# A change to a kernel

A Trainium2 kernel in Tile. Each change is traced through the code before it is run; then its result is given, and at the end why.

## The inputs

From the reference program:

~~~python
D_MODEL = 1024
BATCH = 1
SEQ = 512
DEPTH = 2
RET_HEADS = 4
RET_QK_W = D_MODEL // 2
RET_V_W = D_MODEL
RET_QK_DIM = RET_QK_W // RET_HEADS
RET_V_DIM = RET_V_W // RET_HEADS
RET_CHUNK = 128
ROPE_BASE = 10000.0
SB_HEADS = 8
SB_W = D_MODEL // 2
SB_HEAD_DIM = SB_W // SB_HEADS
SB_BLOCK = 128
SSM_W = D_MODEL // 2
SSM_GROUP = 16
SSM_GROUPS = SSM_W // SSM_GROUP
SSM_STATE = 64
DT_MIN = 1e-3
DT_MAX = 1e-1
EPS = 1e-6
IN_SIZES = (RET_QK_W, RET_QK_W, RET_V_W, RET_V_W,
            SB_W, SB_W, SB_W, SB_W,
            SSM_W, SSM_W,
            D_MODEL, D_MODEL, D_MODEL)
IN_W = sum(IN_SIZES)
kernel_name = "hybrid_retention_stickbreak_s5_gated"
F32 = jnp.float32
_drawn_inputs = setup_inputs
def setup_inputs(seed: int = 0) -> dict:
    key = jax.random.key(seed)
    ks = jax.random.split(key, 24)
    L = DEPTH
    def nrm(k, shape, std):
        return jax.random.normal(k, shape, F32) * std
    def gain(k, shape):
        return 1.0 + 0.05 * jax.random.normal(k, shape, F32)
    n_idx = jnp.arange(SSM_STATE, dtype=F32)
    a_re = -0.5 + 0.01 * jax.random.normal(ks[8], (L, SSM_GROUPS, SSM_STATE), F32)
    a_im = math.pi * n_idx + 0.01 * jax.random.normal(ks[9], (L, SSM_GROUPS, SSM_STATE), F32)
    log_dt = jax.random.uniform(ks[10], (L, SSM_GROUPS), F32, math.log(DT_MIN), math.log(DT_MAX))
    return {
        "x": jax.random.normal(ks[0], (BATCH, SEQ, D_MODEL), F32),
        "norm_g": gain(ks[1], (L, D_MODEL)),
        "w_in": nrm(ks[2], (L, D_MODEL, IN_W), D_MODEL ** -0.5),
        "ret_q_norm": gain(ks[3], (L, RET_QK_DIM)),
        "ret_k_norm": gain(ks[4], (L, RET_QK_DIM)),
        "ret_out_norm": gain(ks[5], (L, RET_V_W)),
        "sb_q_norm": gain(ks[6], (L, SB_HEAD_DIM)),
        "sb_k_norm": gain(ks[7], (L, SB_HEAD_DIM)),
        "ssm_a_re": a_re,
        "ssm_a_im": a_im,
        "ssm_log_dt": log_dt,
        "ssm_b_re": nrm(ks[11], (L, SSM_GROUPS, SSM_STATE, SSM_GROUP), (2 * SSM_GROUP) ** -0.5),
        "ssm_b_im": nrm(ks[12], (L, SSM_GROUPS, SSM_STATE, SSM_GROUP), (2 * SSM_GROUP) ** -0.5),
        "ssm_c_re": nrm(ks[13], (L, SSM_GROUPS, SSM_GROUP, SSM_STATE), SSM_STATE ** -0.5),
        "ssm_c_im": nrm(ks[14], (L, SSM_GROUPS, SSM_GROUP, SSM_STATE), SSM_STATE ** -0.5),
        "ssm_d": nrm(ks[15], (L, SSM_W), 1.0),
        "ssm_w_glu": nrm(ks[16], (L, SSM_W, SSM_W), SSM_W ** -0.5),
        "ssm_b_glu": nrm(ks[17], (L, SSM_W), 0.01),
        "proj_a": nrm(ks[18], (L, RET_V_W, D_MODEL), RET_V_W ** -0.5),
        "proj_b": nrm(ks[19], (L, SB_W, D_MODEL), SB_W ** -0.5),
        "proj_c": nrm(ks[20], (L, SSM_W, D_MODEL), SSM_W ** -0.5),
        "w_out": nrm(ks[21], (L, D_MODEL, D_MODEL), D_MODEL ** -0.5),
    }
def setup_inputs(seed=0):
    import zlib
    import numpy as np
    out = dict(_drawn_inputs(seed))
    spreads = {}
    factors = {'ret_q_norm': 2.697,
     'sb_q_norm': 8.0,
     'sb_k_norm': 7.893,
     'ssm_a_re': 64.0,
     'ssm_a_im': 34.568,
     'ssm_log_dt': 35.36,
     'ssm_b_re': 49.016,
     'ssm_b_im': 48.352,
     'ssm_c_re': 48.824,
     'ssm_c_im': 49.096,
     'ssm_b_glu': 61.674}
    for name, (base, spread) in spreads.items():
        noise = np.random.default_rng([zlib.crc32(name.encode()), seed]).standard_normal(out[name].shape)
        drawn = base * np.exp(spread * noise) if base else spread * noise
        out[name] = __import__('jax').numpy.asarray(drawn.astype(out[name].dtype))
    for name, factor in factors.items():
        out[name] = (out[name] * factor).astype(out[name].dtype)
    return out
~~~

## The kernel

This version passes the check below. Parts that the changes do not touch are left out, as marked.

~~~python
import math
from contextlib import ExitStack
import numpy as np
import concourse.bass as bass
from concourse import mybir
from concourse._compat import with_exitstack
from concourse.masks import make_identity
F32 = mybir.dt.float32
F32R = mybir.dt.float32r
BF16 = mybir.dt.bfloat16
AF = mybir.ActivationFunctionType
ALU = mybir.AluOpType
PSUM = bass.MemoryType.PSUM
P = 128
L = 2
S = 512
D = 1024
NT = 4
EPS = 1e-6
NU = 98
RET_H = 4
SSM_GROUPS = 32
ORDER_TEXT = (
# ... lines 24 to 27 left out
K = dict(
# ... lines 29 to 34 left out
W_TILES, W_BUFS, RAW_BUFS, B_BUFS = K["nw"], K["w"], K["raw"], K["b"]
G_SHARE, V_SHARE = K["g"], K["v"]
SIZES = dict(rq=512, rk=512, rv=1024, rz=1024, sq=512, sk=512, sv=512, sz=512, cu=512, cz=512, ga=1024, gb=1024, gc=1024)
COL = {}
# ... lines 39 to 42 left out
COUNT = dict(sz=4, cz=4, gb=8, pb=4, gc=8, glu=2, pc=4, ga=8, rz=8, pa=8)
BY_TOKEN = "sq sk sv cu rq rk rv0 rv1 out0 out1".split()
ORDER = [
    n + (f":{i}" if n not in BY_TOKEN else "")
    for part in ORDER_TEXT.split()
    for n, r in [(part.split(":") + ["0-"])[:2]]
    for i in ([0] if n in BY_TOKEN else range(int(r.split("-")[0]), int(r.split("-")[1] or COUNT[n] - 1) + 1))
]
PAR = {}
NPAR = 0
# ... lines 53 to 58 left out
CST = {}
NCST = 0
# ... lines 61 to 63 left out
def _tm(w, c0):
    a = w[:, c0 : c0 + 512].reshape(4, 2, P, 512)
    return a.transpose(0, 2, 1, 3).reshape(4, P, 1024)
def _cm(w, c0):
    return w[:, c0 : c0 + 128].reshape(8, P, 128).transpose(1, 0, 2).reshape(1, P, 1024)
def _cm2(w, c0):
    return w[:, c0 : c0 + 256].reshape(4, P, 2, 128).transpose(1, 2, 0, 3).reshape(1, P, 1024)
def _layout(i):
    f = np.float32
    W = np.empty((L, NU, P, 1024), f)
    for l in range(L):
        wi, pa, pb, pc, wg, wo = (i[n][l] for n in ("w_in", "proj_a", "proj_b", "proj_c", "ssm_w_glu", "w_out"))
        parts = []
        for item in ORDER:
# ... lines 78 to 87 left out
            elif n == "pa":
                parts += [_cm(pa, 128 * m)]
            else:
                parts += [_cm(wi, COL[n] + 128 * m)]
        n = 0
# ... lines 93 to 98 left out
    for l in range(L):
        def put(n, a):
            c, s = PAR[n]
            par[l, :, c : c + s] = a
        def pg(a):
            a = np.swapaxes(a, 0, 1).reshape(64, -1)
            return np.concatenate([a, a])
        put("rqg", i["ret_q_norm"][l][None])
        put("rkg", i["ret_k_norm"][l][None])
        put("sqg", np.tile(i["sb_q_norm"][l], 2)[:, None])
        put("skg", np.tile(i["sb_k_norm"][l], 2)[:, None])
# ... lines 110 to 124 left out
    def put(n, a):
        o, s = CST[n]
        c[:, o : o + s] = np.asarray(a, f).reshape(P, s)
# ... lines 128 to 145 left out
def trunk(ctx: ExitStack, tc, x_in, w_in, par_in, bc_in, ng_in, cst_in, rope_in, out):
    nc = tc.nc
    load = {"V": 0.0, "G": 0.0, "T": 0.0}
    def counted(f, engine, each):
        def g(*a, **k):
            o = k["out"] if "out" in k else a[0]
            load[engine] += 0.07 * (engine != "T") + each * math.prod(o.shape[1:])
            return f(*a, **k)
        return g
    TT = counted(nc.vector.tensor_tensor, "V", 1.04e-3)
    TS = counted(nc.vector.tensor_scalar, "V", 1.04e-3)
    STT = counted(nc.vector.scalar_tensor_tensor, "V", 1.2e-3)
    GT, GS = counted(nc.gpsimd.tensor_tensor, "G", 2.2e-3), counted(nc.gpsimd.tensor_scalar, "G", 1.2e-3)
    ACT = nc.scalar.activation
    MM = counted(nc.tensor.matmul, "T", 0.42e-3)
    const = ctx.enter_context(tc.tile_pool(name="const", bufs=1))
    wp = ctx.enter_context(tc.tile_pool(name="wp", bufs=W_TILES))
    bp = ctx.enter_context(tc.tile_pool(name="bp", bufs=B_BUFS))
    sp = ctx.enter_context(tc.tile_pool(name="sp", bufs=8))
    dp = ctx.enter_context(tc.tile_pool(name="dp", bufs=1, space=bass.MemoryType.DRAM))
    ps_mm = ctx.enter_context(tc.tile_pool(name="ps_mm", bufs=3, space=PSUM))
    ps_sm = ctx.enter_context(tc.tile_pool(name="ps_sm", bufs=5, space=PSUM))
    def bt(name, dt=F32, shape=(P, 512)):
        return bp.tile(list(shape), dt, tag="b", name=name)
    def st(name, n):
        return sp.tile([P, n], F32, tag="s", name=name, padded_shape=[P, 64])
    def pmm():
        return ps_mm.tile([P, 512], F32, tag="mm", name="mm")
    def psm(name):
        return ps_sm.tile([P, 512], F32, tag="sm", name=name)
    cst = const.tile([P, NCST], F32, name="cst")
    ident = const.tile([P, P], F32, name="ident")
    identb = const.tile([P, P], BF16, name="identb")
    negm = const.tile([P, P], BF16, name="negm")
    const.tile([P, 152], F32, name="fill")
    hh = const.tile([P, 8, S], F32R, name="hh")
    hl = const.tile([P, 8, S], F32R, name="hl")
    mhalf = const.tile([P, 32], F32, name="mhalf")
    zero1 = const.tile([P, 1], F32, name="zero1")
    const.tile([P, 104], F32, name="fill2")
    x1 = dp.tile([S, D], F32, name="x1")
    def C(n):
        o, s = CST[n]
        return cst[:, o : o + s]
# ... lines 190 to 201 left out
    def spawn(gen, slot, front=False):
        q = due.setdefault(slot, [])
        q.insert(0, gen) if front else q.append(gen)
    def advance(gen, late):
        d = next(gen, None)
        if d == 0:
            late.append(gen)
        elif d:
            spawn(gen, now[0] + d)
    def then(gen):
        spawn(gen, now[0] + 1, True)
    def rsqrt_mean(out_, ssum, n, eps, cols):
        t = st("ms", cols)
        GS(out=t, in0=ssum, scalar1=1.0 / n, scalar2=eps, op0=ALU.mult, op1=ALU.add)
        GT(out=out_, in0=t, in1=mhalf[:, :cols], op=ALU.pow)
    def split(src, name, shape=(P, 512)):
        h = bt(name + "h", F32R, shape)
        l = bt(name + "l", F32R, shape)
        ACT(h, src, AF.Copy)
        TT(out=l, in0=src, in1=h.bitcast(F32), op=ALU.subtract)
        return h, l
    def packed(src, name, op=TT):
        t = bt(name, F32R)
        ACT(t[:, 0:256], src, AF.Copy)
        op(out=t[:, 256:512], in0=src, in1=t[:, 0:256].bitcast(F32), op=ALU.subtract)
        return t
    class Weights:
        def __init__(self):
            self.loaded = self.made = self.taken = self.free = 0
            self.raw, self.units = [], []
        def room(self, n):
            return 2 * (self.made - self.free) + len(self.raw) + n <= W_TILES
        def load(self, n=L * NU):
            while self.loaded < n and len(self.raw) < RAW_BUFS and self.room(1):
                u = self.loaded
                raw = wp.tile([P, 1024], F32, tag="w", name="raw")
                nc.sync.dma_start(out=raw, in_=w_in[u // NU, u % NU])
                self.raw.append(raw)
                self.loaded += 1
        def make(self):
            if not self.raw:
                self.load()
            raw = self.raw[0]
            wh = wp.tile([P, 1024], F32R, tag="w", name="wh")
            wl = wp.tile([P, 1024], F32R, tag="w", name="wl")
            ACT(wh, raw, AF.Copy)
            TT(out=wl, in0=raw, in1=wh.bitcast(F32), op=ALU.subtract)
            self.units.append((wh, wl))
            self.raw.pop(0)
            self.made += 1
        def fill(self):
            while self.made < min(self.free + W_BUFS, L * NU) and self.room(2):
                self.make()
                self.load()
            self.load()
        def take(self):
            if not self.units:
                self.make()
            return self.units.pop(0)
    W = Weights()
    between = []
    def three(ps, a, b, first, last):
        MM(ps, a[0], b[0], start=first, stop=False)
        MM(ps, a[0], b[1], start=False, stop=False)
        MM(ps, a[1], b[0], start=False, stop=last)
    def hblock(k, t):
        return hh[:, k, t * P : t * P + P], hl[:, k, t * P : t * P + P]
    def hstride(k, t):
        return hh[:, k, t : S : 4], hl[:, k, t : S : 4]
    def hrhs(k):
        return hh[:, k, :], hl[:, k, :]
    def token_major(lhs, evac):
        units = []
        def piece(t):
# ... lines 276 to 278 left out
            for k in range(8):
                if k == 4 and between:
                    between.pop()()
                w = units[k // 2]
# ... lines 283 to 288 left out
    def channel_major(w, rhs, nk, off=0):
        ps = pmm()
        for k in range(nk):
            sl = slice(off + 128 * k, off + 128 * k + 128)
            three(ps, (w[0][:, sl], w[1][:, sl]), rhs(k), k == 0, k == nk - 1)
        return ps
    freed = []
    def channel_piece(evac, rhs, nk, n, pair=None):
        if nk == 4:
            if n % 2 == 0:
                pair[:] = [W.take()]
            ps = channel_major(pair[0], rhs, 4, 512 * (n % 2))
            if n % 2:
                freed.append(1)
        else:
            ps = channel_major(W.take(), rhs, 8)
            freed.append(1)
        then(evac(n, ps))
    def transposed(src):
        pt = psm("T4")
        for i in range(4):
            nc.tensor.transpose(pt[:, i * P : i * P + P], src[:, i * P : i * P + P], ident)
        return pt
    def sum_square(xc, ss, c):
        xn = bt("xn")
        ACT(xn, xc, AF.Square, accum_out=ss[:, c : c + 1])
        return xn
    def normalise(t, xh, xn, ss, gB):
        rs = st("rs", 1)
        GT(out=ss[:, 0:1], in0=ss[:, 0:1], in1=ss[:, 1:2], op=ALU.add)
        rsqrt_mean(rs, ss[:, 0:1], D, EPS, 1)
        yield K["n1"]
        for g in range(2):
            STT(out=xn[g], in0=xh[g], scalar=rs, in1=gB[g], op0=ALU.mult, op1=ALU.mult)
        yield K["n2"]
        pts = [transposed(xn[g]) for g in range(2)]
        yield 0
        for g in range(2):
            p3 = pts[g].rearrange("p (q t) -> p q t", q=4)
            dh = hh[:, 4 * g : 4 * g + 4, t * P : t * P + P]
            dl = hl[:, 4 * g : 4 * g + 4, t * P : t * P + P]
            ACT(dh, p3, AF.Copy)
            TT(out=dl, in0=p3, in1=dh.bitcast(F32), op=ALU.subtract)
    def load_gain(l, q=nc.scalar):
        gB = [bt("gB0"), bt("gB1")]
        for c in range(2):
            q.dma_start(out=gB[c], in_=ng_in[l, 512 * c : 512 * c + 512].partition_broadcast(P))
        return gB
    def first_x():
# ... lines 338 to 340 left out
        def spread_gain():
            for c in range(2):
                pg = psm("gain")
                nc.tensor.matmul(pg, ones, rows[c], start=True, stop=True)
                gB.append(bt(f"gB{c}"))
                nc.vector.tensor_copy(out=gB[c], in_=pg)
        def load(t):
            for c in range(2):
                nc.sync.dma_start(out=xs[t][c], in_=x_in[t * P : t * P + P, 512 * c : 512 * c + 512])
# ... lines 350 to 356 left out
        def block(t):
            ss = st("ss", 2)
            xn = [sum_square(xs[t][c], ss, c) for c in range(2)]
            yield from normalise(t, xs[t], xn, ss, gB)
# ... lines 361 to 372 left out
        def second():
            next(b[1])
            next(b[1], None)
        between.append(second)
        next(b[2])
        spawn(b[2], 0)
# ... lines 379 to 382 left out
    for l in range(L):
        pl = const.tile([P, NPAR], F32, name=f"par{l}")
        nc.scalar.dma_start(out=pl, in_=par_in[l])
        pars.append(pl)
    G = SSM_GROUPS
    NS = L * G
    kt = {}
    def kc(n, cols=NS):
        kt[n] = const.tile([P, cols], F32, name=n)
        return kt[n]
    scratch = []
    def ks(n):
        i = len(scratch) % 9
        scratch.append(bt("scratch") if i == 0 else n)
        if i == 0:
            scratch.append(n)
            i = 1
        return scratch[len(scratch) - 1 - i][:, NS * (i - 1) : NS * i]
    def small(n):
        return st(n, NS)
# ... lines 403 to 405 left out
    Y = [kc(n, NS * 9).rearrange("p (g e) -> p g e", e=9) for n in ("y_re", "y_im")]
    fine = [kc(n, NS * 8).rearrange("p (g b) -> p g b", b=8) for n in ("fr", "fi")]
    coar = [kc(n, NS * 8).rearrange("p (g b) -> p g b", b=8) for n in ("cr", "ci")]
    def cmul(o_re, o_im, a_re, a_im, b_re, b_im, tmp, eng=None):
        e = TT if eng is None else eng
        t1, t2, t3 = tmp
        e(out=t1, in0=a_re, in1=b_re, op=ALU.mult)
        e(out=t2, in0=a_im, in1=b_im, op=ALU.mult)
        e(out=t3, in0=a_re, in1=b_im, op=ALU.mult)
        e(out=o_re, in0=t1, in1=t2, op=ALU.subtract)
        e(out=t1, in0=a_im, in1=b_re, op=ALU.mult)
        e(out=o_im, in0=t3, in1=t1, op=ALU.add)
    def tables():
        for l in range(L):
            for n, dst in (("are", are), ("aim", aim), ("ldt", dt_)):
                o, s = PAR[n]
                nc.gpsimd.tensor_copy(out=dst[:, G * l : G * l + G], in_=pars[l][:, o : o + s])
        mag, th, kk = ks("mag"), ks("th"), ks("kk")
        ACT(dt_, dt_, AF.Exp)
# ... lines 425 to 427 left out
        MAGIC = float(1.5 * 2**23)
# ... lines 429 to 432 left out
        yield
        TS(out=kk, in0=th, scalar1=1.0 / two_pi, scalar2=MAGIC, op0=ALU.mult, op1=ALU.add)
        TS(out=kk, in0=kk, scalar1=MAGIC, scalar2=None, op0=ALU.subtract)
        for c in (C1, C2, C3):
            STT(out=th, in0=kk, scalar=-c, in1=th, op0=ALU.mult, op1=ALU.add)
        yield
        sh, ch, ah = ks("sh"), ks("ch"), ks("ah")
        TS(out=th, in0=th, scalar1=0.5, scalar2=math.pi / 2, op0=ALU.mult, op1=ALU.min)
        TS(out=th, in0=th, scalar1=-math.pi / 2, scalar2=None, op0=ALU.max)
        STT(out=ah, in0=th, scalar=-1.0, in1=th, op0=ALU.mult, op1=ALU.max)
        TS(out=ah, in0=ah, scalar1=-1.0, scalar2=math.pi / 2, op0=ALU.mult, op1=ALU.add)
        ACT(sh, th, AF.Sin)
        ACT(ch, ah, AF.Sin)
# ... lines 446 to 448 left out
        STT(out=cs, in0=sh, scalar=-2.0, in1=sh, op0=ALU.mult, op1=ALU.mult)
        TS(out=cs, in0=cs, scalar1=1.0, scalar2=None, op0=ALU.add)
        def cm(o, a, b):
            cmul(o[0], o[1], a[0], a[1], b[0], b[1], (small("m1"), small("m2"), small("m3")))
        q1, q2, q4 = [(ks(n + "r"), ks(n + "i")) for n in ("q1", "q2", "q4")]
        TT(out=q1[0], in0=mag, in1=cs, op=ALU.mult)
# ... lines 455 to 462 left out
        yield
        TS(out=nr, in0=q1[0], scalar1=-1.0, scalar2=None, op0=ALU.add)
        t1, t2 = small("t1"), small("t2")
        TT(out=t1, in0=nr, in1=are, op=ALU.mult)
# ... lines 467 to 482 left out
        TT(out=r8, in0=r8, in1=r8, op=ALU.mult)
        TS(out=sn, in0=sn, scalar1=C("sgn"), scalar2=None, op0=ALU.mult)
        u2, u4 = (ks("u2r"), ks("u2i")), (ks("u4r"), ks("u4i"))
        cm(u2, (cs, sn), (cs, sn))
# ... lines 487 to 490 left out
        def times(tab, lo, m, to, a):
            tmp = [d[:, : NS * m].rearrange("p (g b) -> p g b", b=m) for d in dbl]
            ar, ai = [x if len(x.shape) == 3 else x.unsqueeze(2) for x in a]
            cmul(
                tab[0][:, :, to : to + m], tab[1][:, :, to : to + m], tab[0][:, :, lo : lo + m],
                tab[1][:, :, lo : lo + m], ar.to_broadcast([P, NS, m]), ai.to_broadcast([P, NS, m]), tmp,
            )
# ... lines 498 to 519 left out
    def v3(ap, n=32):
        return ap.rearrange("p (g m) -> p g m", m=n)
    def PRL(l, n):
        o, s = PAR[n]
        return pars[l][:, o : o + s]
    def cmul_steps(o_re, o_im, a_re, a_im, b_re, b_im, tmp, e=GT, every=1):
        t1, t2, t3 = tmp
        for n, (o, a, b, op) in enumerate((
            (t1, a_re, b_re, ALU.mult), (t2, a_im, b_im, ALU.mult), (t3, a_re, b_im, ALU.mult),
            (o_re, t1, t2, ALU.subtract), (t1, a_im, b_re, ALU.mult), (o_im, t3, t1, ALU.add),
        )):
            e(out=o, in0=a, in1=b, op=op)
            if n % every == every - 1:
                yield
    class Coef:
        def __init__(self, l):
            self.l = l
            self.q = [None] * 4
            self.gen = self.emit()
            self.ready = -1
            self.used = 0
            self.start = 0
        def step(self):
            next(self.gen, None)
# ... lines 544 to 549 left out
            def g16(ap):
                return ap.rearrange("p (g m) -> p g m", m=16)
            def col(n):
                return kt[n][:, G * l : G * l + G].unsqueeze(2).to_broadcast([P, G, 16])
# ... lines 554 to 562 left out
        def quarter(self, q, bb, cc):
            l = self.l
            p0 = G * l + 8 * q
            def power(tab, h, rev):
                a = tab[:, p0 + 4 * h : p0 + 4 * h + 4, :]
                a = a[:, :, 0:8][:, :, ::-1] if rev else a[:, :, 1:9]
                return a.unsqueeze(3).to_broadcast([P, 4, 8, 16])
            def sub(ap, g, n):
                return v3(ap, 16)[:, 8 * q + g : 8 * q + g + n, :]
            def mat(ap, h):
                return sub(ap, 4 * h, 4).unsqueeze(2).to_broadcast([P, 4, 8, 16])
            def v48(ap):
                return ap.rearrange("p (g j m) -> p g j m", g=4, j=8)
# ... lines 576 to 578 left out
            for h in range(2):
                ct = bt("ct")
                GT(out=v48(ab[h]), in0=mat(bb[0], h), in1=power(Y[0], h, True), op=ALU.mult)
                yield
                GT(out=v48(ct), in0=mat(bb[1], h), in1=power(Y[1], h, True), op=ALU.mult)
                yield
                GT(out=ab[h], in0=ab[h], in1=ct, op=ALU.add)
                yield
            win = []
            def transpose_in():
                pts = [transposed(ab[i]) for i in range(2)]
                yield 0
                for i in range(2):
                    w = bt(f"win{i}")
                    ACT(w, pts[i], AF.Copy)
                    win.append(w)
            spawn(transpose_in(), now[0] + K["w1"])
            T = [bt("Tr"), bt("Ti")]
            tm = [bt(f"ct{i}") for i in range(3)]
            def v88(ap):
                return ap.rearrange("p (g a b) -> p g a b", g=8, a=8)
            def A(i):
                return coar[i][:, p0 : p0 + 8, :].unsqueeze(3).to_broadcast([P, 8, 8, 8])
            def B(i):
                return fine[i][:, p0 : p0 + 8, :].unsqueeze(2).to_broadcast([P, 8, 8, 8])
            yield from cmul_steps(v88(T[0]), v88(T[1]), A(0), A(1), B(0), B(1), [v88(x) for x in tm], TT, 2)
            ca = sp.tile([P, 8, 9, 16], F32, tag="ca", name="ca", bufs=2)
            for i in range(2):
                h = slice(64 * i, 64 * i + 64)
                nc.gpsimd.tensor_copy(out=ca[h, :, 0, :], in_=sub(cc[i], 0, 8)[h])
            yield
            for h in range(2):
                tm = [bt("ct0"), bt("ct1")]
                GT(out=v48(tm[0]), in0=mat(cc[0], h), in1=power(Y[0], h, False), op=ALU.mult)
                yield
                GT(out=v48(tm[1]), in0=mat(cc[1], h), in1=power(Y[1], h, False), op=ALU.mult)
                yield
                GT(out=ca[:, 4 * h : 4 * h + 4, 1:9, :], in0=v48(tm[0]), in1=v48(tm[1]), op=ALU.add)
                yield
            b2 = bt("b2").rearrange("p (g k m) -> p g k m", g=16, k=2)[:, 0:8]
            for i in range(2):
                h = slice(64 * i, 64 * i + 64)
                nc.gpsimd.tensor_copy(out=b2[h], in_=sub(bb[i], 0, 8)[h].unsqueeze(2).to_broadcast([64, 8, 2, 16]))
            yield
            mt = [bt("mt0"), bt("mt1")]
            for i in range(2):
                nc.gpsimd.memset(mt[i], 0.0)
            yield
            def within():
                pk = psm("pk")
                for g in range(8):
                    MM(
                        pk[32 * (g % 4) : 32 * (g % 4) + 32, 128 * (g // 4) : 128 * (g // 4) + P],
                        b2[:, g].rearrange("p k m -> p (k m)"), ca[:, g, 0:8, :].rearrange("p a b -> p (a b)"),
                        start=True, stop=True,
                    )
                yield 0
                kk = bt("kk")[:, 0:256]
                k3, p3 = v3(kk, P), v3(pk[:, 0:256], P)
                TS(out=k3, in0=p3, scalar1=C("even"), scalar2=None, op0=ALU.mult)
                STT(out=k3[:, :, 16:P], in0=p3[:, :, 0:112], scalar=C("odd"), in1=k3[:, :, 16:P], op0=ALU.mult, op1=ALU.add)
                for h in range(2):
                    STT(
                        out=k3[:, h, 0:32], in0=C("irep"), scalar=PRL(l, "dsk")[:, 2 * q + h : 2 * q + h + 1],
                        in1=k3[:, h, 0:32], op0=ALU.mult, op1=ALU.add,
                    )
                yield K["w3"]
                for i in range(4):
                    for t in range(4):
                        m = 2 * (t % 2)
                        dst = v3(mt[t // 2], P)[32 * i : 32 * i + 32, m : m + 2, 32 * i : P]
                        src = k3[32 * t : 32 * t + 32, :, 0 : P - 32 * i]
                        if t // 2:
                            ACT(dst, src, AF.Copy)
                        else:
                            nc.gpsimd.tensor_copy(out=dst, in_=src)
                self.q[q] = win, ca, mt, T
                self.ready = q
            spawn(within(), now[0] + K["w2"])
            yield
    coefs = [Coef(l) for l in range(L)]
    def layer(l, last, base):
        def PR(n):
            return PRL(l, n)
        coef = coefs[l]
        sq, sk, sv = [], [], [None] * NT
        def head_norm(ps, heads, decay=None):
            d = 512 // heads
            s2 = bt("sq2")
            ACT(s2, ps, AF.Square)
            ss, rs = st("ss", heads), st("rs", heads)
            nc.vector.tensor_reduce(out=ss, in_=v3(s2, d), axis=mybir.AxisListType.X, op=ALU.add)
            rsqrt_mean(rs, ss, d, EPS, heads)
            return rs
        def scaled(ps, rs, heads):
            d = 512 // heads
            qn = bt("qn")
            TT(out=v3(qn, d), in0=v3(ps, d), in1=rs.unsqueeze(2).to_broadcast([P, heads, d]), op=ALU.mult)
            return qn
        def qk_evac(dst, gain, l1, l2):
            def evac(t, ps):
                rs = head_norm(ps, 8)
                yield l1
                qn = scaled(ps, rs, 8)
                yield l2
                pt = transposed(qn)
                yield 0
                for i in range(4):
                    if t == 0:
                        dst.append(bt("sqk"))
                    o, a = dst[i][:, t * P : t * P + P], pt[:, i * P : i * P + P]
                    if i < 2:
                        ACT(o, a, AF.Copy, scale=gain)
                    else:
                        TS(out=o, in0=a, scalar1=gain, scalar2=None, op0=ALU.mult)
            return evac
        def sv_evac(t, ps):
            sv[t] = bt("sv")
            ACT(sv[t], ps, AF.Copy)
            yield
        U = [None] * 4
        def cu_evac(j, ps):
            for q in range(4):
                if j == 0:
                    U[q] = bt("U")
                ACT(U[q].rearrange("p (g j m) -> p g j m", g=8, j=4)[:, :, j, :], v3(ps[:, q * P : q * P + P], 16), AF.Copy)
            yield
        g = [None] * 4
        def ssm(q):
            win, ca, mt, T = coef.q[q]
            p0 = G * l + 8 * q
            pu = transposed(U[q])
            yield 0
            ut = bt("ut")
            for k in range(2):
                src = pu[64 * k : 64 * k + 64].rearrange("p (i c j) -> p i c j", i=4, j=2)
                for j in range(2):
                    dst = ut[64 * j : 64 * j + 64].rearrange("p (i k c) -> p i k c", i=4, k=2)
                    ACT(dst[:, :, k, :], src[:, :, :, j], AF.Copy)
            yield K["s1"]
            ps = psm("S")
            for n in range(8):
                sl = slice(n * 64, n * 64 + 64)
                MM(ps[:, sl], win[n // 4][:, n % 4 * P : n % 4 * P + P], ut[:, sl], start=True, stop=True)
            yield 0
            H, tm, tx = bt("H"), bt("tm"), bt("tx")
            lo, hi = slice(0, 64), slice(64, P)
            TT(out=tm, in0=ps, in1=T[0], op=ALU.mult)
            TT(out=tx[lo], in0=ps[hi], in1=T[1][hi], op=ALU.mult)
            TT(out=tx[hi], in0=ps[lo], in1=T[1][lo], op=ALU.mult)
            yield K["s2"]
            TT(out=tm, in0=tm, in1=tx, op=ALU.add)
            for n in range(8):
                sl = slice(n * 64, n * 64 + 64)
                nc.vector.tensor_tensor_scan(
                    tm[:, sl], r8[:, p0 + n : p0 + n + 1].to_broadcast([P, 64]), tm[:, sl], 0.0, ALU.mult, ALU.add
                )
            nc.gpsimd.memset(v3(H, 64)[:, :, 0:1], 0.0)
            yield K["s3"]
            def sh0(ap):
                return v3(ap, 64)[:, :, 0:63]
            def sh1(ap):
                return v3(ap, 64)[:, :, 1:64]
            TT(out=sh1(H), in0=sh0(tm), in1=sh0(T[0]), op=ALU.mult)
            TT(out=sh0(tx)[lo], in0=sh0(tm)[hi], in1=sh0(T[1])[hi], op=ALU.mult)
            TT(out=sh0(tx)[hi], in0=sh0(tm)[lo], in1=sh0(T[1])[lo], op=ALU.mult)
            TT(out=sh1(H), in0=sh1(H), in1=sh0(tx), op=ALU.subtract)
            yield K["s4"]
            py = psm("py")
            for i in range(4):
                for part in range(2):
                    for n in (i, i + 4):
                        sl = slice(n * 64, n * 64 + 64)
                        o = py[64 * (n // 4) : 64 * (n // 4) + 64, n % 4 * P : n % 4 * P + P]
                        k = 2 * (n % 2) + n // 4
                        if part == 0:
                            MM(o, ut[:, sl], mt[n % 4 // 2][:, k * P : k * P + P], start=True, stop=False)
                        else:
                            MM(o, H[:, sl], ca[:, n, 1:9, :].rearrange("p a b -> p (a b)"), start=False, stop=True)
            coef.used = q + 1
            yield 0
            ysb = bt("ysb")
            ACT(
                ysb.rearrange("p (j g m) -> p g j m", j=8, g=4), py.rearrange("p (g j m) -> p g j m", g=4, j=8), AF.Copy
            )
            yield K["s5"]
            pt = transposed(ysb)
            yield 0
            y = bt("y")
            for k in range(2):
                src = pt[64 * k : 64 * k + 64].rearrange("p (i h c) -> p i h c", i=4, h=2)
                for h in range(2):
                    dst = y[64 * h : 64 * h + 64].rearrange("p (c i k) -> p i c k", i=4, k=2)
                    ACT(dst[:, :, :, k], src[:, :, h, :], AF.Copy)
            u, sg = bt("gu"), bt("gs")
            ACT(u, y, AF.Square, scale=math.sqrt(0.044715))
            yield K["s6"]
            STT(out=u, in0=u, scalar=1.0, in1=y, op0=ALU.add, op1=ALU.mult)
            yield 0
            ACT(sg, u, AF.Sigmoid, scale=2.0 * math.sqrt(2.0 / math.pi))
            TT(out=y, in0=y, in1=sg, op=ALU.mult)
            g[q] = y
            if q == 3:
                for i in range(4):
                    yield 1
                    gs[i] = split(g[i], "g")
                    if i:
                        while zc[i - 1] is None:
                            yield 1
                        GT(out=g[i - 1], in0=g[i - 1], in1=zc[i - 1], op=ALU.mult)
                yield 1
                GT(out=g[3], in0=g[3], in1=zc[3], op=ALU.mult)
        gs, yc, yb, mg, ya = [None] * 4, [None] * 4, [None] * 4, [None] * 8, [None] * 8
        zc, zb = [None] * 4, [None] * 4
        pair = []
        def silu_evac(dst):
            def evac(m, ps):
                sg = bt("silu")
                ACT(sg, ps, AF.Sigmoid)
                yield 0
                TT(out=sg, in0=ps, in1=sg, op=ALU.mult)
                dst[m] = sg
            return evac
        def glu_evac(m, ps):
            sg = bt("glu")
            ACT(sg, ps, AF.Sigmoid, bias=PR("bglu")[:, m : m + 1])
            TT(out=g[m], in0=g[m], in1=sg, op=ALU.mult)
            yc[m] = split(g[m], "yc")
            yield
# ... lines 808 to 810 left out
        def gate_evac(n):
            def evac(m, ps):
                sg = sigs[n, m] = bt("gate")
                ACT(sg, ps, AF.Sigmoid)
                yield
            return evac
        def proj_evac(n):
            def evac(m, ps):
                sg = sigs.pop((n, m))
                TT(out=sg, in0=ps, in1=sg, op=ALU.mult)
                if acc[m] is None:
                    acc[m] = sg
                else:
                    TT(out=acc[m], in0=acc[m], in1=sg, op=ALU.add)
                added[m] += 1
                if added[m] == 3:
                    mg[m] = split(acc[m], "mg")
                yield
            return evac
        sbo = [None] * 4
        def sb_pair(pr):
# ... lines 832 to 836 left out
            ql = [bt("ql0", F32R), bt("ql1", F32R)]
            for h in range(2):
                r, o = half[h], half[1 - h]
                ACT(qd[h][r, :], qf[r, :], AF.Copy)
                ACT(ks[h][r, :], kf[r, :], AF.Copy)
                nc.gpsimd.memset(ql[h][o, :].bitcast(F32), 0.0)
                TT(out=ql[h][r, :], in0=qf[r, :], in1=qd[h][r, :].bitcast(F32), op=ALU.subtract)
                TT(out=ks[h][o, :], in0=kf[r, :], in1=ks[h][r, :].bitcast(F32), op=ALU.subtract)
                nc.gpsimd.tensor_copy(out=qd[h][o, :], in_=qd[h][r, :])
            yield K["b1"]
            def scores(ps, off, h, b):
                n = 128 * (b + 1)
                c = slice(b * P, b * P + P)
                MM(ps[:, off : off + n], qd[h][:, c], ks[h][:, 0:n], start=True, stop=False)
                MM(ps[:, off : off + n], ql[h][:, c], ks[h][:, 0:n], start=False, stop=False)
                MM(ps[:, off + n - P : off + n], identb, negm, start=False, stop=True)
            def weights_of(ps, segs, sg):
                end = sum(segs[-1])
                kp = bt("kp")
                ACT(kp[:, 0:end], ps[:, 0:end], AF.Sigmoid, scale=-0.125)
                ACT(sg, ps[:, 0:end], AF.Sigmoid, scale=0.125)
                for off, n in segs:
                    v = kp[:, off + 1 : off + n][:, ::-1]
                    nc.vector.tensor_tensor_scan(v, v, zero1.to_broadcast([P, n - 1]), 1.0, ALU.mult, ALU.add)
                TT(out=sg[:, 0 : end - 1], in0=sg[:, 0 : end - 1], in1=kp[:, 1:end], op=ALU.mult)
            w1 = bt("w1")
            wt0, wt13, wt2 = [None] * 2, [None] * 2, bt("wt2")
            def wblk(h, b, kb):
                c = kb * P + (128 if b == 2 else 256 * h if b == 1 else 0)
                return (w02[h], w1, w02[h], w3[h])[b][:, c : c + P]
            def turn(h):
                pts = []
                for blocks in (
                    [(b, 0) for b in range(4)], [(1, 1), (2, 1), (3, 1), (3, 3)], [(2, 2), (3, 2)],
                ):
                    pt = psm("wt")
                    for i, (b, kb) in enumerate(blocks):
                        nc.tensor.transpose(pt[:, i * P : i * P + P], wblk(h, b, kb), ident)
                    pts.append(pt)
                return pts
            def turned(h, pts):
                wt0[h], wt13[h] = bt("wt0"), bt("wt13")
                ACT(wt0[h], pts[0], AF.Copy)
                nc.vector.tensor_copy(out=wt13[h], in_=pts[1])
                ACT(wt2[:, 256 * h : 256 * h + 256], pts[2][:, 0:256], AF.Copy)
            for h in range(2):
                ps = psm("z3")
                scores(ps, 0, h, 3)
                if h == 1:
                    pts = turn(0)
                yield 0
                w3[h] = bt("w3")
                weights_of(ps, [(0, 512)], w3[h])
                if h == 1:
                    turned(0, pts)
                yield K["b2"]
                ps, ps1 = psm("z02"), psm("z1")
                scores(ps, 0, h, 0)
                scores(ps, 128, h, 2)
                scores(ps1, 0, h, 1)
                yield 0
                w02[h] = bt("w02")
                weights_of(ps, [(0, 128), (128, 384)], w02[h])
                weights_of(ps1, [(0, 256)], w1[:, 256 * h : 256 * h + 256])
                yield K["b3"]
            pts = turn(1)
            yield 0
            turned(1, pts)
            yield K["b4"]
            po = psm("sbo")
            for kb in range(4):
                for h in range(2):
                    c = slice(128 * pr + 64 * h, 128 * pr + 64 * h + 64)
                    w = (wt0[h], wt13[h][:, 0:384], wt2[:, 256 * h : 256 * h + 256], wt13[h][:, 384:512])[kb]
                    MM(po[half[h], 128 * kb : 512], sv[kb][:, c], w, start=kb == 0, stop=kb == 3)
            yield 0
            sbo[pr] = bt("sbo")
            nc.vector.tensor_copy(out=sbo[pr], in_=po)
            yield K["b5"]
            while zb[pr] is None:
                yield 1
            TT(out=sbo[pr], in0=sbo[pr], in1=zb[pr], op=ALU.mult)
            if pr < 3:
                yield 1
            yb[pr] = split(sbo[pr], "yb")
        qT, kT, ktok = [], [], [None] * NT
        rv = [[None] * 2 for _ in range(NT)]
        ytok = [[None] * 2 for _ in range(NT)]
        r4h = [P, 4, P]
        def load_rope(gain, rope):
            for i in range(2):
                rope.append(bt("rope"))
                nc.scalar.dma_start(out=rope[i], in_=rope_in[i])
            yield 1
            gv = gain.rearrange("p (a d) -> p a d", a=2)
            for i in range(2):
                r = rope[i].rearrange("p (t a d) -> p t a d", t=4, a=2)
                gi = (gv[:, ::-1, :] if i else gv).unsqueeze(1).to_broadcast([P, 4, 2, 64])
                GT(out=r, in0=r, in1=gi, op=ALU.mult)
        def ret_evac(rope, decay, dst, keep):
            def evac(t, ps):
                rs = head_norm(ps, 4)
                yield K["r1"]
                TT(out=rs, in0=rs, in1=decay[:, 4 * t : 4 * t + 4], op=ALU.mult)
                qn = scaled(ps, rs, 4)
                yield K["r2"]
                m1, m2 = bt("m1"), bt("m2")
                if keep:
                    ktok[t] = m1
                cosb = rope[0][:, t * P : t * P + P].unsqueeze(1).to_broadcast(r4h)
                sinb = rope[1][:, t * P : t * P + P].rearrange("p (a d) -> p a d", a=2).unsqueeze(1)
                TT(out=v3(m1, P), in0=v3(qn, P), in1=cosb, op=ALU.mult)
                GT(
                    out=m2.rearrange("p (h a d) -> p h a d", h=4, a=2),
                    in0=qn.rearrange("p (h a d) -> p h a d", h=4, a=2)[:, :, ::-1, :],
                    in1=sinb.to_broadcast([P, 4, 2, 64]), op=ALU.mult,
                )
                yield K["r3"]
                TT(out=m1, in0=m1, in1=m2, op=ALU.add)
                yield K["r4"]
                pt = transposed(m1)
                yield 0
                dst.append(bt("rT"))
                ACT(dst[t], pt, AF.Copy)
            return evac
        def rv_evac(c):
            def evac(t, ps):
                rv[t][c] = bt("rv")
                ACT(rv[t][c], ps, AF.Copy)
                yield
            return evac
        state = [None, None]
        def ret_chunk(n):
            pt = psm("rs")
            for h in range(4):
                hs = slice(h * P, h * P + P)
                MM(pt[:, hs], kT[n][:, hs], qT[n][:, hs], start=True, stop=True)
            yield 0
            sT = bt("sT")
            TT(out=v3(sT, P), in0=v3(pt, P), in1=C("tri").unsqueeze(1).to_broadcast(r4h), op=ALU.mult)
            keep = n < NT - 1
            def halves(c):
                cs = slice(256 * c, 256 * c + 256)
                return (
                    split(rv[n][c], "rvs"), packed(sT[:, cs], "sTs"),
                    packed(ktok[n][:, cs], "kts", GT) if keep else None,
                )
            part = halves(0)
            yield K["t1"]
            for c in range(2):
                vs, sTs, ks = part
                po = psm("ro")
                for i in range(2):
                    h = 2 * c + i
                    hs = slice(h * P, h * P + P)
                    sl = slice(256 * i, 256 * i + 256)
                    two = [slice(P * i, P * i + P), slice(256 + P * i, 256 + P * i + P)]
                    v = [x[:, sl] for x in vs]
                    three(po[:, sl], [sTs[:, x] for x in two], v, True, n == 0)
                    if n:
                        MM(po[:, sl], qT[n][:, hs], state[c][:, sl], start=False, stop=True)
                if keep:
                    pk = psm("rkv")
                    for i in range(2):
                        h = 2 * c + i
                        sl = slice(256 * i, 256 * i + 256)
                        two = [slice(P * i, P * i + P), slice(256 + P * i, 256 + P * i + P)]
                        three(pk[:, sl], [ks[:, x] for x in two], [x[:, sl] for x in vs], True, True)
                yield 0
                if not keep:
                    pass
                elif n == 0:
                    state[c] = bt(f"state{c}")
                    nc.vector.tensor_copy(out=state[c], in_=pk)
                else:
                    TT(out=state[c], in0=state[c], in1=pk, op=ALU.add)
                if c == 0:
                    part = halves(1)
                s2 = bt("sq2")
                ACT(s2, po, AF.Square)
                ss, rs = st("ss", 2), st("rs", 2)
                nc.vector.tensor_reduce(out=ss, in_=v3(s2, 256), axis=mybir.AxisListType.X, op=ALU.add)
                rsqrt_mean(rs, ss, 256, EPS, 2)
                yield K["t3"]
                ytok[n][c] = bt("yt")
                TT(out=v3(ytok[n][c], 256), in0=v3(po, 256), in1=rs.unsqueeze(2).to_broadcast([P, 2, 256]), op=ALU.mult)
        def rz_evac(m, ps):
            pt = psm("yaT")
            for t in range(NT):
                nc.tensor.transpose(
                    pt[:, t * P : t * P + P], ytok[t][m // 4][:, (m % 4) * P : (m % 4) * P + P], ident
                )
            sg = bt("rz")
            ACT(sg, ps, AF.Sigmoid)
            STT(out=sg, in0=ps, scalar=PR("rog")[:, m : m + 1], in1=sg, op0=ALU.mult, op1=ALU.mult)
            yield 0
            TT(out=sg, in0=pt, in1=sg, op=ALU.mult)
            ya[m] = split(sg, "ya")
        gB = []
        src = x_in if l == 0 else x1
        dst = out if last else x1
        xh = [[None] * 2 for _ in range(NT)]
        xn = [[None] * 2 for _ in range(NT)]
        ssx = []
        def load_x(c):
            if c == 0 and not last:
                gB.extend(load_gain(l + 1))
            for t in range(NT):
                xh[t][c] = bt("xh")
                nc.scalar.dma_start(out=xh[t][c], in_=src[t * P : t * P + P, 512 * c : 512 * c + 512])
            yield
        def out_evac(c):
            def evac(t, ps):
                TT(out=xh[t][c], in0=ps, in1=xh[t][c], op=ALU.add)
                nc.scalar.dma_start(out=dst[t * P : t * P + P, 512 * c : 512 * c + 512], in_=xh[t][c])
                if not last:
                    if c == 0:
                        ssx.append(st("ss", 2))
                    xn[t][c] = sum_square(xh[t][c], ssx[t], c)
                    if c == 1:
                        yield from normalise(t, xh[t], xn[t], ssx[t], gB)
                yield
            return evac
        def cm(name, evac, rhs, nk):
            per = 2 if nk == 4 else 1
            for m in range(COUNT[name]):
                pieces[f"{name}:{m}"] = [
                    lambda n=per * m + i: channel_piece(evac, rhs, nk, n, pair) for i in range(per)
                ]
        def mk_rhs(k, t):
            return tuple(m[:, t * P : t * P + P] for m in mg[k])
# ... lines 1068 to 1096 left out
        def quarters():
            q = len(starts) - 1
            if q < 4 and coef.ready >= q and now[0] >= starts[-1]:
                spawn(ssm(q), now[0])
                starts.append(now[0] + K["ssm_gap"])
        for i in range(4):
            spawn(sb_pair(i), at["sv"] + 3 + K["sb0"] + K["sb_gap"] * i)
        for n in range(NT):
            spawn(ret_chunk(n), at["rv1"] + K["ret0"] + K["ret_gap"] * n)
        for n, gain, rope in ("rq", "rqg", ropes[0]), ("rk", "rkg", ropes[1]):
            spawn(load_rope(PR(gain), rope), at[n] - K["ret_pre"])
        spawn(load_x(0), at["out0"] + K["x0"])
        spawn(load_x(1), at["out0"] + K["x1"])
        def chain(*gens):
            for x in gens:
                yield from x
        background = chain(tables(), coef.gen) if l == 0 else coef.gen
        first = at["sv"] + 3 + K["sb0"]
        turn = first + 3 * K["sb_gap"]
        quiet = {*range(first - 1, first + 3), *range(turn, turn + 6)}
        for name, m in mains:
# ... lines 1118 to 1125 left out
            W.fill()
            while i not in quiet and load["G"] < G_SHARE * load["T"] and load["V"] < V_SHARE * load["T"]:
                if next(background, "end") == "end":
                    break
# ... lines 1130 to 1147 left out
_INS = ["x", "w", "par", "bc", "ng", "cst", "rope"]
def kernel(**inputs):
# ... lines 1150 to 1155 left out
    for name in _INS:
        a = np.ascontiguousarray(ins[name])
        arrays[f"in_{name}"] = a
        args.append(nc.dram_tensor(f"in_{name}", a.shape, mybir.dt.from_np(a.dtype), kind="ExternalInput").ap())
    args.append(nc.dram_tensor("out_0", (S, D), F32, kind="ExternalOutput").ap())
# ... lines 1161 to 1165 left out
~~~

## The check

Each version is built for the chip and then run in the instruction-level simulator with its race detector on. The run must end, and the outputs must be finite and agree with the reference within bounds. A version can fail by a data race, a semaphore race, a deadlock, NaN or inf, wrong values, a read of memory that it has not written, or a refusal by the build. The simulator fills memory that was never written with NaN and refuses most reads of bytes that still belong to an earlier tile. Tile gives a tile its slot at its first write; tiles of one tag take their slots in the order in which the code first writes them, while other ready work may be reordered; a deadlock over slots is found when the kernel is built.

## Change 1, to the kernel above

~~~diff
--- before.py
+++ after.py
@@ -676,21 +676,28 @@
             TT(out=v3(qn, d), in0=v3(ps, d), in1=rs.unsqueeze(2).to_broadcast([P, heads, d]), op=ALU.mult)
             return qn
         def qk_evac(dst, gain, l1, l2):
+            two = []
             def evac(t, ps):
                 rs = head_norm(ps, 8)
                 yield l1
-                qn = scaled(ps, rs, 8)
+                two.append(scaled(ps, rs, 8))
+                if t % 2 == 0:
+                    return
+                both = list(two)
+                two.clear()
                 yield l2
-                pt = transposed(qn)
+                pts = [transposed(qn) for qn in both]
                 yield 0
-                for i in range(4):
-                    if t == 0:
-                        dst.append(bt("sqk"))
-                    o, a = dst[i][:, t * P : t * P + P], pt[:, i * P : i * P + P]
-                    if i < 2:
-                        ACT(o, a, AF.Copy, scale=gain)
-                    else:
-                        TS(out=o, in0=a, scalar1=gain, scalar2=None, op0=ALU.mult)
+                for j, pt in enumerate(pts):
+                    for i in range(4):
+                        if t == 1 and j == 0:
+                            dst.append(bt("sqk"))
+                        c = (t - 1 + j) * P
+                        o, a = dst[i][:, c : c + P], pt[:, i * P : i * P + P]
+                        if i < 2:
+                            ACT(o, a, AF.Copy, scale=gain)
+                        else:
+                            TS(out=o, in0=a, scalar1=gain, scalar2=None, op0=ALU.mult)
             return evac
         def sv_evac(t, ps):
             sv[t] = bt("sv")
@@ -934,6 +941,7 @@
                 gi = (gv[:, ::-1, :] if i else gv).unsqueeze(1).to_broadcast([P, 4, 2, 64])
                 GT(out=r, in0=r, in1=gi, op=ALU.mult)
         def ret_evac(rope, decay, dst, keep):
+            two = []
             def evac(t, ps):
                 rs = head_norm(ps, 4)
                 yield K["r1"]
@@ -953,11 +961,17 @@
                 )
                 yield K["r3"]
                 TT(out=m1, in0=m1, in1=m2, op=ALU.add)
+                two.append(m1)
+                if t % 2 == 0:
+                    return
+                both = list(two)
+                two.clear()
                 yield K["r4"]
-                pt = transposed(m1)
+                pts = [transposed(x) for x in both]
                 yield 0
-                dst.append(bt("rT"))
-                ACT(dst[t], pt, AF.Copy)
+                for pt in pts:
+                    dst.append(bt("rT"))
+                    ACT(dst[-1], pt, AF.Copy)
             return evac
         def rv_evac(c):
             def evac(t, ps):
~~~

### Trace

**Step 1. Hunks.**
- Hunk 1, `qk_evac`: adds a closure list `two`. `qn` (tag "b") of an even token is kept. The odd token transposes both into two "sm" PSUM tiles. `dst` gets its four "sqk" tiles at `t == 1 and j == 0`. The column offset becomes `(t - 1 + j) * P`.
- Hunk 2, `ret_evac`: adds a closure list `two`.
- Hunk 3, `ret_evac`: keeps `m1` (tag "b") of an even token. The odd token takes two "sm" tiles and appends two "rT" tiles, written through `dst[-1]`.

**Step 2. Generator protocol.** An even token now hits `return` after its last product. `advance` calls `next(gen, None)`, gets `None`, and `elif d:` drops it. No StopIteration escapes. The bodies still contain `yield`, so each evac is still a generator, as `then(evac(n, ps))` in the channel case expects. The call inside `piece` is left out.

**Step 3. Does `two` hold the right pair?** With token pieces in consecutive slots s, s+1, s+2, s+3, every token has the same delay l1, so the appends happen at s+1+l1, s+2+l1, and so on.
- t=0: `two=[qn0]`, then return.
- t=1: `two=[qn0, qn1]`. `both=list(two)` copies it, and `two.clear()` empties it before `yield l2`.
- t=2: `[qn2]`.
- t=3: `[qn2, qn3]`.

Could t=2 append before t=1 clears? Append, copy and clear share one resumption with no yield between them, so it cannot, whatever l2 is. In `ret_evac` the append likewise sits after equal delays r1, r2, r3, and `two.append(m1)` and the clear share one resumption. `two` belongs to each call of `qk_evac` or `ret_evac`. The lines that make those calls are omitted; `dst`, gain, rope and decay already bind one call to one projection.

**Step 4. Columns and indices.** For t=1, j=0 gives c=0 and j=1 gives c=128. For t=3, c is 256 and 384. `pts[0]` is token t-1 and `pts[1]` is token t. All 512 columns of each `dst[i]` are written once. The append runs for i=0..3 before `dst[i]` is indexed: at i=0 the list has length 1. At j=1 no append happens. Every `o, a` pair is [128,128], fp32 PSUM to fp32 SBUF, the same operands as before. The `gain` scalar is still a [P,1] column. Nothing illegal appears.

For ret, t=1 appends index 0 and writes `dst[-1]`, which is index 0, from `pts[0]`. It then appends index 1 from `pts[1]`. At t=3 indices 2 and 3 follow. Thus `kT[n]` is token n, and `ktok[t] = m1` is still set per token.

**Step 5. Is anything read before it exists?** The last pair's resumption is t=3's own, at exactly the old slot, so the completed q and k tiles arrive when they did. `sb_pair` works across 512 columns (`c = slice(b * P, ...)` for b up to 3), so it already had to follow t=3. Its loading lines are partly left out.

For retention, `ret_chunk(0)` reads `kT[0]` and `qT[0]`, which now arrive one slot later; token 2 does too. Would `kT[0]` be missing at `at["rv1"] + K["ret0"]`? The values of K and ORDER_TEXT are left out. `ret_chunk(0)` also waits for both rv halves, and two projections of four token pieces separate the start of rk from the end of rv1 if the order is as in `BY_TOKEN`. A one-slot slip is absorbed unless the retention delays were tuned to the very last slot. The printed lines cannot show such a miss, so this remains a risk and not a finding.

**Step 6. Lifetime of the kept tiles.** `qn0` is written, then read by PE transposes one slot later than before. Tile's release of the "b" slot follows all accessors, so the later read extends its life; no stale handle is used. `m1` was complete at `TT(out=m1, ...)` before the append, and the transpose reads that result through a tracked dependency.

**Step 7. Does "b" overflow and deadlock?** For sq and sk in the first pair, one extra `qn` lives one slot longer, but four "sqk" tiles start one slot later, so the pool has less in it. For t=2 one extra tile lives one slot. In ret with `keep` false, the extra `m1` replaces the "rT" tile that used to exist over that slot, which is neutral; with `keep` true, `ktok[t]` keeps `m1` anyway. `B_BUFS` is omitted, but the only growth is one tile for one slot, early in the layer.

**Step 8. PSUM "sm", five slots.** Each holds [P,512] fp32, 2 KiB, one bank; 3 "mm" plus 5 "sm" fill 8 banks, unchanged. A pair needs two. Suppose the slot also holds `sb_pair`'s `z3` and its three "wt" tiles: six in all.
- Order z3, wt, wt, wt, pt, pt: the sixth waits for z3. Its readers are the two `weights_of` sigmoids, which come first in the late phase and depend on none of the others.
- Order pt, pt, z3, wt, wt, wt: the sixth waits for the first pt, whose evacuation into "rT" is the first late work.

Would in-order "b" first writes close a cycle? A cycle would need an earlier-coded "b" tile to depend on the sixth PSUM tile. `late.append(gen)` follows the emission order, so the tiles coded first are drained by the work coded first. A retention `po` held over t3 takes one or two slots, yet a pair's banks still drain by ACT/TS without needing `po`. No cycle appears.

**Step 9. Engine races.** Two transposed tiles are separate banks. The PE writes one bank while ACT or DVE reads another. The Trainium skill's PSUM page names a collision only within one bank and quadrant, so draining `pts[0]` beside writes to `pts[1]` is clean. Within a bank, i<2 goes to ACT and i≥2 to DVE, which would collide if unordered; these are tracked accesses to one tile that Tile serialises by bank. Transposes use their own full start, and no accumulation group is shared.

**Step 10. Background pacing.** The eight `TS` evacuations of a pair add their `load["V"]` at once instead of over two slots, about 0.4 per four tokens' half. `background` may move by a step; `quarters` waits on `coef.ready >= q`, which adapts. No index depends on it.

**Step 11. Weighing.** Data, columns and order all hold. The riskiest new access is `kT[0]`/`qT[0]` in `ret_chunk(0)`, one slot later than before, covered by the rv0 and rv1 pieces in between. Next comes the doubled "sm" demand, covered by late work draining in emission order. The forecast is a pass, with residual risk from hidden constants and tile pressure, where a failure would most likely be a build-time stop or deadlock.

Verdict before the run: it passes the check (chance of passing: 83 in 100).

### Result

The version passed the check.

## Why change 1 passed

A near version read memory that it had not written, or went out of bounds:

~~~text
RuntimeError: Attempt to read data for sbuf tensor sqk_817 (id: 171) accessed memory that's partially uninitialized
~~~

From that version to this one:

~~~diff
--- before.py
+++ after.py
@@ -684,7 +684,8 @@
                 if t % 2 == 0:
                     return
+                both = list(two)
+                two.clear()
                 yield l2
-                pts = [transposed(qn) for qn in two]
-                two.clear()
+                pts = [transposed(qn) for qn in both]
                 yield 0
                 for j, pt in enumerate(pts):
@@ -964,7 +965,8 @@
                 if t % 2 == 0:
                     return
+                both = list(two)
+                two.clear()
                 yield K["r4"]
-                pts = [transposed(x) for x in two]
-                two.clear()
+                pts = [transposed(x) for x in both]
                 yield 0
                 for pt in pts:
~~~

Each evac body is a generator resumed in later slots, and one `two` list is shared by all tokens of a projection. The risk is that another token appends between an odd token's append and its use of the list.

Here `two.append(...)`, `both = list(two)` and `two.clear()` run in one resumption with no `yield` between them. So `both` holds tokens t-1 and t, whatever `l2` or `K["r4"]` is.

The near version read and cleared `two` only after `yield l2`. If token 2, but not token 3, appends during that delay, token 1 transposes three tiles and the clear discards `qn2`. Token 3 then finds only its own tile, and `c = (t - 1 + j) * P` puts it at columns 256 to 383. Columns 384 to 511 of the "sqk" tile stay unwritten. The message names `sqk_817` as "partially uninitialized", which fits. That exact interleaving is likely, since the values of `l2` and the slots are not printed.

The same edit in `ret_evac` takes the pair before `yield K["r4"]`; there each tile goes to `dst[-1]` in list order, with no column computed from `t`, so a third tile in the list would not be misplaced. The message does not name a `ret_evac` tile, and that edit was not run alone. The deciding rule comes from the code: a shared list that is appended to and cleared, like `two`, and whose tiles are placed by the token's own `t`, must hold just that token's pair when it is used; taking it before the generator suspends ensures this if another token can append during the delay.

On a chip. No chip run of this version is shown, and a pass in the simulator leaves that open.

The trace in hindsight. The forecast was right. Step 3 decided it: append, copy and clear share one resumption, so no other token can intervene.
Step 10 is false in "The eight `TS` evacuations of a pair": only i=2 and i=3 take `TS`, so two transposed tiles give four. Each adds 0.07 + 128 × 1.04e-3, about 0.203. The two moved from the even token add about 0.41.
Step 5 miscounts in "two projections of four token pieces separate the start of rk from the end of rv1": in the order of `BY_TOKEN` that span holds three, rk, rv0 and rv1, and only the two rv projections follow the end of rk.
Steps 5, 7 and 8 rested on left-out slots, `K` and `B_BUFS`, or on an assumed drain order. The pass settles, for the simulator, the doubts over late `kT[0]`, tile pressure and "sm" demand. It does not prove the general arguments given for them.

To carry over. When generator-based evacuations batch tiles through a shared list, check that the group is copied out and the list cleared before the next `yield`; otherwise run the next tokens' appends by hand through the delay.
